# A change to a kernel

A Trainium2 kernel in Tile. Each change is traced through the code before it is run; then its result is given, and at the end why.

## The reference

~~~python
import math
import jax, jax.numpy as jnp
from jax import lax
import numpy as np
D_MODEL = 1024
BATCH = 1
SEQ = 1024
DEPTH = 1
CHUNK = 64
D_MIX = D_MODEL
SB_HEADS = 8
SB_HEAD_DIM = 64
D_SB = SB_HEADS * SB_HEAD_DIM
CONV_GROUPS = 8
D_CONV = D_MIX - D_SB
CONV_WIDTH = 3
D_FF = 2816
Q_BLOCK = 128
EPS = 1e-6
D_IN = 3 * D_SB + 3 * D_CONV
kernel_name = "hybrid_stickbreaking_shortconv_macaron"
def rmsnorm(x, g):
    xf = x.astype(jnp.float32)
    y = xf * lax.rsqrt(jnp.mean(xf * xf, axis=-1, keepdims=True) + EPS)
    return (y * g.astype(jnp.float32)).astype(x.dtype)
def swiglu(h, w_gate, w_up, w_down):
    return (jax.nn.silu(h @ w_gate) * (h @ w_up)) @ w_down
def stick_breaking_attention(q, k, v):
    b, h, s, d = q.shape
    n_blk = s // Q_BLOCK
    scale = 1.0 / math.sqrt(d)
    kf = k.astype(jnp.float32)
    vf = v.astype(jnp.float32)
    key_pos = jnp.arange(s)
    q_blocks = q.reshape(b, h, n_blk, Q_BLOCK, d).transpose(2, 0, 1, 3, 4)
    def one_block(args):
        q_blk, blk = args
        z = jnp.einsum('bhqd,bhkd->bhqk', q_blk.astype(jnp.float32), kf) * scale
        q_pos = blk * Q_BLOCK + jnp.arange(Q_BLOCK)
        strict = key_pos[None, :] < q_pos[:, None]
        log_beta = jax.nn.log_sigmoid(z)
        log_keep = jnp.where(strict, log_beta - z, 0.0)
        later = lax.cumsum(log_keep, axis=3, reverse=True) - log_keep
        a = jnp.where(strict, jnp.exp(log_beta + later), 0.0)
        return jnp.einsum('bhqk,bhkd->bhqd', a, vf)
    out = lax.map(one_block, (q_blocks, jnp.arange(n_blk)))
    return out.transpose(1, 2, 0, 3, 4).reshape(b, h, s, d).astype(q.dtype)
def short_conv_mixer(gate_b, gate_c, u, conv_w, conv_b):
    s = u.shape[1]
    xc = gate_c * u
    pad = jnp.pad(xc, ((0, 0), (CONV_WIDTH - 1, 0), (0, 0)))
    y = conv_b
    for i in range(CONV_WIDTH):
        y = y + pad[:, i:i + s, :] * conv_w[i]
    return gate_b * y
def hybrid_mixer(h, w_in, conv_w, conv_b, sb_out_norm, conv_out_norm, w_out):
    b, s, _ = h.shape
    proj = h @ w_in
    q, k, v, gate_b, gate_c, u = jnp.split(
        proj, [D_SB, 2 * D_SB, 3 * D_SB, 3 * D_SB + D_CONV, 3 * D_SB + 2 * D_CONV], axis=-1)
    def heads(t):
        return t.reshape(b, s, SB_HEADS, SB_HEAD_DIM).transpose(0, 2, 1, 3)
    y_sb = stick_breaking_attention(heads(q), heads(k), heads(v))
    y_sb = y_sb.transpose(0, 2, 1, 3).reshape(b, s, D_SB)
    y_conv = short_conv_mixer(gate_b, gate_c, u, conv_w, conv_b)
    y = jnp.concatenate([rmsnorm(y_sb, sb_out_norm), rmsnorm(y_conv, conv_out_norm)], axis=-1)
    return y @ w_out
def setup_inputs(seed: int = 0) -> dict:
    key = jax.random.key(seed)
    ks = jax.random.split(key, 20)
    def w(k, shape, fan_in):
        return jax.random.normal(k, shape, jnp.float32) * fan_in ** -0.5
    def gain(k, shape):
        return 1.0 + 0.02 * jax.random.normal(k, shape, jnp.float32)
    return {
        "x": jax.random.normal(ks[0], (BATCH, SEQ, D_MODEL), jnp.float32),
        "ffn1_norm": gain(ks[1], (DEPTH, D_MODEL)),
        "ffn1_w_gate": w(ks[2], (DEPTH, D_MODEL, D_FF), D_MODEL),
        "ffn1_w_up": w(ks[3], (DEPTH, D_MODEL, D_FF), D_MODEL),
        "ffn1_w_down": w(ks[4], (DEPTH, D_FF, D_MODEL), D_FF),
        "mix_norm": gain(ks[5], (DEPTH, D_MODEL)),
        "w_in": w(ks[6], (DEPTH, D_MODEL, D_IN), D_MODEL),
        "conv_w": w(ks[7], (DEPTH, CONV_WIDTH, D_CONV), CONV_WIDTH),
        "conv_b": 0.01 * jax.random.normal(ks[8], (DEPTH, D_CONV), jnp.float32),
        "sb_out_norm": gain(ks[9], (DEPTH, D_SB)),
        "conv_out_norm": gain(ks[10], (DEPTH, D_CONV)),
        "w_out": w(ks[11], (DEPTH, D_MIX, D_MODEL), D_MIX),
        "ffn2_norm": gain(ks[12], (DEPTH, D_MODEL)),
        "ffn2_w_gate": w(ks[13], (DEPTH, D_MODEL, D_FF), D_MODEL),
        "ffn2_w_up": w(ks[14], (DEPTH, D_MODEL, D_FF), D_MODEL),
        "ffn2_w_down": w(ks[15], (DEPTH, D_FF, D_MODEL), D_FF),
        "final_norm": gain(ks[16], (D_MODEL,)),
    }
def reference(x, ffn1_norm, ffn1_w_gate, ffn1_w_up, ffn1_w_down, mix_norm, w_in, conv_w, conv_b,
              sb_out_norm, conv_out_norm, w_out, ffn2_norm, ffn2_w_gate, ffn2_w_up, ffn2_w_down,
              final_norm):
    for l in range(DEPTH):
        x = x + 0.5 * swiglu(rmsnorm(x, ffn1_norm[l]), ffn1_w_gate[l], ffn1_w_up[l], ffn1_w_down[l])
        x = x + hybrid_mixer(rmsnorm(x, mix_norm[l]), w_in[l], conv_w[l], conv_b[l],
                             sb_out_norm[l], conv_out_norm[l], w_out[l])
        x = x + 0.5 * swiglu(rmsnorm(x, ffn2_norm[l]), ffn2_w_gate[l], ffn2_w_up[l], ffn2_w_down[l])
    return rmsnorm(x, final_norm)
_drawn_inputs = setup_inputs
def setup_inputs(seed=0):
    import zlib
    import numpy as np
    out = dict(_drawn_inputs(seed))
    spreads = {}
    factors = {'ffn1_norm': 5.002,
     'conv_b': 8.0,
     'sb_out_norm': 5.739,
     'conv_out_norm': 5.721,
     'ffn2_norm': 8.0,
     'final_norm': 2.855}
    for name, (base, spread) in spreads.items():
        noise = np.random.default_rng([zlib.crc32(name.encode()), seed]).standard_normal(out[name].shape)
        drawn = base * np.exp(spread * noise) if base else spread * noise
        out[name] = __import__('jax').numpy.asarray(drawn.astype(out[name].dtype))
    for name, factor in factors.items():
        out[name] = (out[name] * factor).astype(out[name].dtype)
    return out
~~~

## The kernel

This version passes the check below. Parts that the changes do not touch are left out, as marked.

~~~python
import heapq
import math
from contextlib import ExitStack
import concourse.bass as bass
import concourse.tile as tile
from concourse import mybir
from concourse.masks import make_identity
from concourse._compat import with_exitstack
F32 = mybir.dt.float32
F32R = mybir.dt.float32r
AF = mybir.ActivationFunctionType
ALU = mybir.AluOpType
PSUM = bass.MemoryType.PSUM
DRAM = bass.MemoryType.DRAM
P = 128
S = 1024
D = 1024
DFF = 2816
HEADS = 8
HD = 64
DSB = HEADS * HD
DCONV = 512
HALF = 512
EPS = 1e-6
NEG = -1.0e30
EXP_CAP = 2.0**43
STAGES = ((0, 0), (1, 0), (10, 4), (3, 1), (6, 2), (8, 3), (7, 2), (4, 1), (2, 0), (11, 5), (9, 3), (5, 1))
FILL = (0.769, 0.666, 0.641, 0.799)
FIRST, AHEAD = 16, 3
STRETCH = 3
@with_exitstack
def hybrid_block(ctx: ExitStack, tc: tile.TileContext, t: dict):
    nc = tc.nc
    NK = D // P
    NF = DFF // P
    const = ctx.enter_context(tc.tile_pool(name="const", bufs=1))
    sb = ctx.enter_context(tc.tile_pool(name="sb", bufs=1))
    ps = ctx.enter_context(tc.tile_pool(name="ps", bufs=1, space=PSUM))
    dr = ctx.enter_context(tc.tile_pool(name="dr", bufs=1, space=DRAM))
    uid = [0]
    def nm(s):
        uid[0] += 1
        return f"{s}_{uid[0]}"
    def s(dt=F32):
        return sb.tile([P, HALF], dt, name=nm("s"), tag="s", bufs=72)
    def w4(dt=F32R):
        return sb.tile([P, S], dt, name=nm("w"), tag="w", bufs=10)
    def bank():
        return ps.tile([P, HALF], F32, name=nm("ps"), tag="ps", bufs=8)
    def small(shape=(P, 4), dt=F32):
        return sb.tile(list(shape), dt, name=nm("sm"), tag="sm", bufs=16)
    pending, clock, seq = [], [0], [0]
    def after(n, fn, *args):
        seq[0] += 1
        heapq.heappush(pending, (clock[0] + n, seq[0], fn, args))
    def next_event():
        _, _, fn, args = heapq.heappop(pending)
        fn(*args)
    def need(have, key):
        while key not in have:
            next_event()
        return have[key]
    def mm(out, lhs, rhs, **kw):
        nc.tensor.matmul(out, lhs, rhs, **kw)
        clock[0] += 1
        while pending and pending[0][0] <= clock[0]:
            next_event()
    last_silu, last_scaled = [None], [None]
    def behind(inst, earlier):
        tc.add_manual_dep(inst.ins, earlier.ins.name,
                          mybir.DependencyInfo(mybir.DependencyClass.NoSync, mybir.DependencyReason.DATA),
                          reason="order of the queue")
    def f(ap):
        return ap.bitcast(F32)
    def exact(name, fill):
        raw = s()[:, :P]
        fill(raw)
        out = const.tile([P, P], F32R, name=name)
        return out, nc.vector.tensor_copy(out, raw)
    ones_r, _ = exact("ones_r", lambda a: nc.vector.memset(a, 1.0))
    ident_r, ident_done = exact("ident_r", lambda a: make_identity(nc, a))
    ident, ones = f(ident_r), f(ones_r)
    mhalf = const.tile([P, 4], F32, name="mhalf")
    nc.vector.memset(mhalf, -0.5)
    def tri(name, fill_ge, fill_lt):
        raw = s()[:, :P]
        nc.gpsimd.memset(raw, fill_ge)
        nc.gpsimd.affine_select(
            out=raw, in_=raw, compare_op=ALU.is_ge, fill=fill_lt, base=0,
            pattern=[[-1, P]], channel_multiplier=1,
        )
        out = const.tile([P, P], F32R, name=name)
        nc.vector.tensor_copy(out, raw)
        return out
# ... lines 95 to 97 left out
    for name, n in rows:
        part = int(name != "ffn1_norm")
        gcol[name] = part, g0.get(part, 0)
        g0[part] = g0.get(part, 0) + n
    def gains_in(part):
        raw = s()[: g0[part], :P]
        for name, n in rows:
            src = t[name]
            src = src.rearrange("l i (k p) -> (l i k) p", p=P) if name == "conv_w" else src.rearrange(
                "l (k p) -> (l k) p", p=P)
            if gcol[name][0] == part:
                at = gcol[name][1]
                nc.sync.dma_start(out=raw[at : at + n, :], in_=src)
        return raw
    def gains_turn(part, raw):
        n = g0[part]
        gains[part] = const.tile([P, n], F32, name=f"gains{part}")
        gp = bank()
        nc.tensor.transpose(out=gp[:, :n], in_=raw, identity=ident[:n, :n])
        inst = nc.vector.tensor_copy(gains[part], gp[:, :n])
        behind(inst, ident_done)
        return inst
    def gain(name, k):
        part, c = gcol[name]
        return gains[part][:, c + k : c + k + 1]
    def split(hi, lo, x):
        nc.scalar.copy(hi, x)
        nc.vector.tensor_tensor(out=lo, in0=x, in1=f(hi), op=ALU.subtract)
        return hi, lo
    def scaled_split(hi, lo, x, scale):
        last_scaled[0] = nc.scalar.activation(hi, x, AF.Identity, scale=scale)
        nc.vector.scalar_tensor_tensor(out=lo, in0=x, scalar=scale, in1=f(hi), op0=ALU.mult, op1=ALU.subtract)
        return hi, lo
    class Loads:
        def __init__(self):
            self.specs, self.raw = None, []
        def load(self):
            spec = next(self.specs, None)
            if spec is None:
                return
            raw = sb.tile([P, 2 * S], F32, name=nm("raw"), tag="raw", bufs=2)
            for c0, n, view, src in spec:
                nc.sync.dma_start(out=view(raw[:, c0 : c0 + n]), in_=src)
            self.raw.append((raw, max(c0 + n for c0, n, _, _ in spec)))
        def take(self):
            return self.raw.pop(0)
    L = Loads()
    class Stream:
        def __init__(self):
            self.left, self.ready = 0, []
        def prepare(self):
            if self.ready or not self.left:
                return
            self.left -= 1
            raw = L.take()[0][:, :S]
            self.ready.append(split(w4(), w4(), raw))
            L.load()
        def __call__(self, ahead=6):
            self.prepare()
            if ahead is not None:
                after(ahead, self.prepare)
            return self.ready.pop(0)
    W = Stream()
    def mm3(out, lhs, rhs, start, stop, **kw):
        mm(out, lhs[0], rhs[0], start=start, stop=False, **kw)
        yield
        mm(out, lhs[0], rhs[1], start=False, stop=False, **kw)
        yield
        mm(out, lhs[1], rhs[0], start=False, stop=stop, **kw)
        yield
    def wk(w, k):
        return (w[0][:, k * P : (k + 1) * P], w[1][:, k * P : (k + 1) * P])
# ... lines 170 to 182 left out
    def run(gen):
        for _ in gen:
            pass
    def hs(hf):
        return slice(hf * HALF, (hf + 1) * HALF)
    class Rms:
        def __init__(self, ntiles, stretch=1):
            self.stretch = stretch
            self.n, self.left, self.acc, self.res, self.then = ntiles * P, ntiles, None, {}, None
        def add(self, x):
            if self.acc is None:
                self.acc = s()
                nc.scalar.activation(self.acc, x, AF.Square)
            else:
                sq = s()
                nc.scalar.activation(sq, x, AF.Square)
                nc.vector.tensor_tensor(out=self.acc, in0=self.acc, in1=sq, op=ALU.add)
            self.left -= 1
            if not self.left:
                after(10 * self.stretch, self.sums)
        def sums(self):
            st = bank()
            for j in range(4):
                nc.tensor.matmul(st[:, j : j + 1], self.acc[:, j * P : (j + 1) * P], ones[:, 0:1],
                                 start=True, stop=True)
            after(4 * self.stretch, self.columns, st)
        def columns(self, st):
            col = self.res["col"] = rsqrt_mean(st[:, 0:4], 4, self.n)
            after(8 * self.stretch, self.diagonals, col)
        def diagonals(self, col):
# ... lines 213 to 219 left out
            nc.vector.tensor_copy(ch, col)
            nc.vector.tensor_tensor(out=cl, in0=col, in1=f(ch), op=ALU.subtract)
            dh, dl = s(F32R), s(F32R)
            for j in range(4):
# ... lines 224 to 226 left out
            after(8 * self.stretch, self.broadcast, dh, dl)
        def broadcast(self, dh, dl=None):
            o = bank()
            if dl is None:
                nc.tensor.matmul(o, ones, dh, start=True, stop=True)
            else:
                nc.tensor.matmul(o, ones_r, dh, start=True, stop=False)
                nc.tensor.matmul(o, ones_r, dl, start=False, stop=True)
            after(4 * self.stretch, self.rows, o)
        def rows(self, o):
            row = s()
            nc.scalar.copy(row, o)
            self.res["row"] = row
            if self.then:
                self.then(row)
    def rsqrt_mean(sums, n, nfeat):
        v = small()[:, :n]
        nc.vector.tensor_scalar(out=v, in0=sums, scalar1=1.0 / nfeat, scalar2=EPS, op0=ALU.mult, op1=ALU.add)
        r = small()[:, :n]
        nc.gpsimd.tensor_tensor(out=r, in0=v, in1=mhalf[:, :n], op=ALU.pow)
        return r
    def normed(x, g, rms, hi, lo):
        y = s()
        nc.vector.scalar_tensor_tensor(out=y, in0=x, scalar=g, in1=rms, op0=ALU.mult, op1=ALU.mult)
        return split(hi, lo, y)
    class Norm:
        def __init__(self, gname):
            self.gname, self.a, self.x = gname, {}, {}
            self.st = [Rms(NK), Rms(NK)]
        def feed(self, k, hf, src, x, delay=10):
            self.x[k, hf] = x
            self.a[k, hf] = scaled_split(s(F32R), s(F32R), src, gain(self.gname, k))
            after(delay, self.st[hf].add, x)
        def __call__(self, k, hf):
            return self.a[k, hf]
        def col(self, hf):
            return need(self.st[hf].res, "col")
        def row(self, hf):
            return need(self.st[hf].res, "row")
        def rescale(self, k, hf):
            normed(self.x.pop((k, hf)), gain(self.gname, k), self.row(hf), *self.a[k, hf])
    x_tiles = {}
    def xT(d, hf):
        if (d, hf) not in x_tiles:
            x_tiles[d, hf] = s()
        return x_tiles[d, hf]
    w_in, w_out = t["w_in"][0], t["w_out"][0]
    QCOL, KCOL, VCOL, BCOL, CCOL, UCOL = (i * DSB for i in range(6))
    NQ = NF // 2
    FACTORS = ("P2", "P1", "P3", "P6", "P7", "P5", "Q4")
    c_sp = [dr.tile([7, NQ, P, HALF], F32, name=f"c_sp{i}") for i in range(2)]
    UPTO = (2, 3, 3, 3, 5, 6, 6, 6, 8, 9, 9, 9) + (NQ,) * 4
    MADE = (21, 22, 25, 35, 42, 43, 46, 56, 63, 64, 67) + (7 * NQ,) * 5
    TURNS = [(i % 4, UPTO[i - 4] if i > 3 else 0, n) for i, n in enumerate(UPTO)]
    def part(c0, src, **kw):
        n = src.shape[0] // P
        c = src.shape[1]
        return c0, n * c, (lambda a: a.rearrange("p (k c) -> p k c", c=c)), src.rearrange("(k p) c -> p k c", p=P)
    def ffn_weights(i, pre, nstd):
        wg, wu, wd = (t[f"{pre}_w_{n}"][0] for n in ("gate", "up", "down"))
        for m in range(int(i == 0), nstd):
            for w in (wg, wu):
                yield [part(0, w[:, m * P : (m + 1) * P])]
        for m in range(nstd, NF):
            yield [part(j * S, w[:, m * P : (m + 1) * P]) for j, w in enumerate((wg, wu))]
        for j, (g, q0, q1) in enumerate(TURNS):
            if i:
                continue
            n = (q1 - q0) * P
            rows = wd[2 * q0 * P : 2 * q1 * P].rearrange("(k two p) c -> two p k c", two=2, p=P)
            yield [(b * n, n, (lambda a: a.rearrange("p (k c) -> p k c", c=P)),
                    rows[two, :, :, d * P : (d + 1) * P])
                   for b, (two, d) in enumerate(((1, g), (0, g), (1, g + 4), (0, g + 4)))]
        for q in range(NQ * i):
            yield [part(0, wd[2 * q * P : 2 * (q + 1) * P])]
    def mixer_weights():
        def columns(c0):
            return [part(0, w_in[:, c0 : c0 + P])]
        def pairs(p):
            for c0 in (QCOL, KCOL):
                yield columns(c0 + p * P)
        def gates(i):
            for c0 in (CCOL, UCOL):
                yield columns(c0 + i * P)
        for _ in range(2):
            for k in VORDER:
                yield [part(j * DSB, w_in[kk * P : (kk + 1) * P, VCOL : VCOL + DSB]) for j, kk in enumerate(k)]
        yield from pairs(0)
        for i in range(2):
            yield from gates(i)
            yield columns(BCOL + i * P)
            yield from pairs(i + 1)
        yield from gates(2)
        yield from pairs(3)
        yield from gates(3)
        for i in (2, 3):
            yield columns(BCOL + i * P)
        for k0 in (4, 4, 0):
            for c in range(4):
                yield [part(0, w_out[k0 * P : (k0 + 4) * P, c * 2 * P : (c + 1) * 2 * P])]
    VORDER = ((0, 4), (1, 5), (2, 6), (3, 7))
    STD = (3, 3)
    N_MIXER = 8 + 8 + 12 + 12
    def all_weights():
        yield from ffn_weights(0, "ffn1", STD[0])
        yield from mixer_weights()
        yield from ffn_weights(1, "ffn2", STD[1])
    L.specs = all_weights()
    def gated(g, act):
        o = [s(), s()]
        for hf in range(2):
            rms = act.row(hf)
            nc.vector.tensor_tensor(out=o[hf], in0=rms, in1=g[hf], op=ALU.mult)
            nc.scalar.activation(o[hf], o[hf], AF.Silu)
            nc.vector.tensor_tensor(out=o[hf], in0=o[hf], in1=rms, op=ALU.mult)
        return o
    def left(raw, n=HALF, late="P7"):
        a = {}
        def blk(i, m=1):
            return raw[:, i * n : (i + m) * n]
        def pair(dt=F32R):
            return w4(dt)[:, : 2 * n]
        def halves(hi, lo, *names):
            for i, name in enumerate(names):
                a[name] = (hi[:, i * n : (i + 1) * n], lo[:, i * n : (i + 1) * n])
        def two(ap):
            return ap.rearrange("p (n c) -> p n c", c=n)
        yield a
        halves(*split(pair(), pair(), blk(0, 2)), "P2", "P1")
        yield
        y = pair(F32)
        nc.vector.tensor_tensor(out=two(y), in0=two(blk(1, 2)), in1=blk(3).unsqueeze(1).to_broadcast([P, 2, n]),
                                op=ALU.add)
        nc.vector.tensor_tensor(out=blk(3), in0=y[:, :n], in1=blk(2), op=ALU.add)
        nc.vector.tensor_tensor(out=blk(0), in0=blk(3), in1=blk(0), op=ALU.add)
        yield
        def wide():
            hi, lo = pair(), pair()
            split(two(hi), two(lo), two(raw[:, : 4 * n])[:, 0::3])
            halves(hi, lo, "P3", "P6")
        def narrow():
            halves(*split(pair(), pair(), y), "P7", "P5")
        for step in (wide, narrow) if late == "P7" else (narrow, wide):
            step()
            yield
        a["Q4"] = split(s(F32R)[:, :n], s(F32R)[:, :n], blk(2))
        L.load()
        yield
    def left_back(g, q0, q1):
        a = {}
        n = (q1 - q0) * P
        def load(to, i):
            nc.sync.dma_start(out=to.rearrange("p (k c) -> p k c", c=P),
                              in_=c_sp[1][i, q0:q1, :, g * P : (g + 1) * P].rearrange("k p c -> p k c"))
        def begin(i):
            raw = w4(F32)[:, : 2 * n]
            for j in range(2):
                load(raw[:, j * n : (j + 1) * n], i + j)
            return raw
        yield a
        raw = begin(0)
        yield
        for i, after_it in ((0, 4), (4, 2), (2, 6)):
            now = raw
            if after_it < 6:
                raw = begin(after_it)
            else:
                raw = s()[:, :n]
                load(raw, 6)
            parts = split(w4()[:, : 2 * n], w4()[:, : 2 * n], now)
            for j in range(2):
                a[FACTORS[i + j]] = tuple(x[:, j * n : (j + 1) * n] for x in parts)
            yield
        a["Q4"] = split(s(F32R)[:, :n], s(F32R)[:, :n], raw)
        yield
    def right(x, y):
        b = {}
        yield b
        def parts(name, tiles):
            b[name] = [split(s(F32R), s(F32R), a) for a in tiles]
        def comb(out, i, j, op):
            nc.vector.tensor_tensor(out=out, in0=i, in1=j, op=op)
            return out
        def four(k0, hf):
            return [y(k0 + i, hf) for i in range(4)]
        b11 = four(4, 0)
        parts("P1", b11)
        yield
        b21 = four(0, 0)
        parts("P2", b21)
        yield
        b22, b12 = four(0, 1), four(4, 1)
        yield
        t3 = [comb(s(), b22[i], b12[i], ALU.subtract) for i in range(4)]
        parts("P7", t3)
        yield
        t1 = [comb(b11[i], b11[i], b12[i], ALU.subtract) for i in range(4)]
        parts("P5", t1)
        yield
        t2 = [comb(b12[i], t1[i], b22[i], ALU.add) for i in range(4)]
        parts("P6", t2)
        yield
        parts("Q4", [comb(b21[i], t2[i], b21[i], ALU.subtract) for i in range(4)])
        yield
        parts("P3", b22)
        yield
    BANK = {"P1": 0, "P2": 0, "P6": 1, "P7": 2, "Q4": 2, "P5": 3, "P3": 3}
    FEW, ALL = ("P1", "P6", "P2", "P7", "P5", "Q4", "P3"), ("P1", "P2", "P7", "P5", "P6", "Q4", "P3")
    class Blocks:
        def __init__(self, a, b, n):
            self.a, self.b, self.n, self.o, self.done = a, b, n, {}, set()
        def product(self, name):
            i = BANK[name]
            first = i not in self.o
            if first:
                self.o[i] = bank()
            o = self.o[i]
            for k in range(self.n):
                run(mm3(o, wk(self.a[name], k), self.b(name, k), first and k == 0,
                        k == self.n - 1 and name in ("P2", "P6", "Q4", "P3"), skip_group_check=True))
            self.done.add(name)
            return o
        def complete(self, name, *names):
            return name in names and set(names) <= self.done
    class Unit(Blocks):
        def __init__(self, a, b, out):
            super().__init__(a, lambda name, k: b[name][k], 4)
            self.out = out
        def do(self, name):
            o = self.product(name)
            if name == "P1":
                self.p1 = s()
                nc.scalar.copy(self.p1, o)
            if name == "P2":
                self.s0 = s()
                last_silu[0] = nc.scalar.activation(self.s0, o, AF.Silu)
            if name == "P6":
                self.u2 = self.p1
                nc.vector.tensor_tensor(out=self.u2, in0=self.p1, in1=o, op=ALU.subtract)
            if self.complete(name, "P6", "P7"):
                self.u3 = s()
                nc.vector.tensor_tensor(out=self.u3, in0=self.u2, in1=self.o[2], op=ALU.add)
            if self.complete(name, "P6", "P7", "P5"):
                nc.vector.tensor_tensor(out=self.u3, in0=self.u3, in1=self.o[3], op=ALU.add)
            if name == "Q4":
                u = s()
                nc.vector.tensor_tensor(out=u, in0=self.u2, in1=o, op=ALU.add)
                self.store(0, u, self.s0)
            if name == "P3":
                nc.vector.tensor_tensor(out=self.u2, in0=self.u2, in1=o, op=ALU.add)
                last_silu[0] = nc.scalar.activation(self.u2, self.u2, AF.Silu)
                self.store(1, self.u3, self.u2)
        def store(self, hf, u, g):
            nc.vector.scalar_tensor_tensor(out=u, in0=u, scalar=-0.5, in1=g, op0=ALU.mult, op1=ALU.mult)
            self.out(hf, u)
    class Aside:
        def __init__(self, i):
            self.sp, self.op = c_sp[i], ALU.add if i else ALU.subtract
            self.names = (("P1", "P5", "P2", "P3", "P7", "P6", "Q4"), ("P1", "P7", "P2", "Q4", "P5", "P6", "P3"))[i]
            self.raw = 0, 2, 3, (1 if i else None)
            self.even = {}
        def put(self, j, i, x):
            nc.gpsimd.dma_start(out=self.sp[FACTORS.index(self.names[i]), j], in_=x)
        def comb(self, out, x, y, op):
            nc.vector.tensor_tensor(out=out, in0=x, in1=y, op=op)
            return out
        def take(self, m, hf, x):
            j, odd = divmod(m, 2)
            if not odd:
                if not hf:
                    self.e0 = x
                    self.put(j, 0, x)
                else:
                    self.e1 = x
                    self.t1 = self.comb(s(), self.e0, x, self.op)
                    self.put(j, 1, self.t1)
            elif not hf:
                self.o0 = x
                self.put(j, 2, x)
            else:
                self.put(j, 3, x)
                t2 = self.comb(s(), self.t1, x, ALU.add)
                self.put(j, 5, t2)
                t3 = self.comb(self.e1, x, self.e1, self.op)
                self.put(j, 4, t3)
                t4 = self.comb(s(), t2, self.o0, self.op)
                self.put(j, 6, t4)
        def __call__(self, m):
            return lambda hf, x: self.take(m, hf, x)
    def gate_up(i, act, started, nstd):
        out = Aside(i)
        def hidden(m, o, u):
            for hf in range(2):
                nc.vector.scalar_tensor_tensor(out=o[hf], in0=o[hf], scalar=0.5, in1=u[hf], op0=ALU.mult,
                                               op1=ALU.mult)
                out.take(m, hf, o[hf])
        def normed_in_place(k, hf):
            x = act.x[k, hf]
            nc.vector.scalar_tensor_tensor(out=x, in0=x, scalar=gain(act.gname, k), in1=act.row(hf),
                                           op0=ALU.mult, op1=ALU.mult)
            return x
        rights = right(act.x, normed_in_place)
        b = next(rights)
        for m in range(nstd):
            if m == 0 and started:
                continue
            ahead = m == nstd - 1
            g, u = [bank(), bank()], [bank(), bank()]
            run(both(g, W(), NK, act))
            if m == 1 and started:
                hidden(0, gated(started[0], act), started[1])
            o = gated(g, act)
            if ahead:
                next(rights)
            run(both(u, W(), NK, act))
            hidden(m, o, u)
            if ahead:
                next(rights)
                next(rights)
        preps = [left(L.take()[0]) for _ in range(2)]
        units = [Unit(next(p), b, out(nstd + j)) for j, p in enumerate(preps)]
        for p in preps:
            next(p)
        for name in ALL:
            if name not in b:
                next(rights)
            for p in preps:
                next(p, None)
            for u in units:
                u.do(name)
        act.x.clear()
        x_tiles.clear()
        prep = left(L.take()[0])
        a = next(prep)
        run(prep)
        for m in range(nstd + 2, NF):
            unit = Unit(a, b, out(m))
            if m + 1 < NF:
                prep = left(L.take()[0])
                a = next(prep)
            else:
                prep = iter(())
                makers[i] = Prep(i)
                makers[i].begin(0)
            for n, name in enumerate(FEW):
                unit.do(name)
                next(prep, None)
                if i in makers:
                    makers[i].step()
                    makers[i].upto(UPTO[0] * (n + 1))
            run(prep)
        makers[i].end()
    ring, lefts = {}, {}
    ORDER = ("P1", "P7", "P5", "P6", "P2", "Q4", "P3")
    def rights_back(ahead=4):
        todo = [(q, name) for q in range(NQ) for name in ORDER]
        raws = []
        def load():
            q, name = todo[len(raws)]
            raws.append(s())
            nc.sync.dma_start(out=raws[-1], in_=c_sp[0][FACTORS.index(name), q])
        for i, (q, name) in enumerate(todo):
            while len(raws) < min(len(todo), i + ahead):
                load()
            ring.setdefault(q, {})[name] = split(s(F32R), s(F32R), raws[i])
            yield
    def rights_rows():
        def done(name, x):
            b[name] = split(s(F32R), s(F32R), x)
        def comb(out, x, y, op):
            nc.vector.tensor_tensor(out=out, in0=x, in1=y, op=op)
            return out
        for q in range(NQ):
            b = ring[q] = {}
            raw, _ = L.take()
            b11, b12, b21, b22 = (raw[:, i * HALF : (i + 1) * HALF] for i in range(4))
            done("P1", b11)
            comb(b11, b11, b12, ALU.subtract)
            yield
            done("P7", comb(b12, b22, b12, ALU.subtract))
            yield
            done("P5", b11)
            yield
            done("P6", comb(b11, b11, b22, ALU.add))
            yield
            done("P2", b21)
            comb(b21, b11, b21, ALU.subtract)
            yield
            done("Q4", b21)
            yield
            done("P3", b22)
            L.load()
            yield
    class Prep:
        def __init__(self, i):
            self.i, self.made, self.lefts = i, 0, iter(())
            self.rights = rights_rows() if i else rights_back()
        def upto(self, n):
            while self.made < n:
                next(self.rights)
                self.made += 1
        def begin(self, j):
            if j < len(TURNS):
                g, q0, q1 = TURNS[j]
                self.lefts = left_back(g, q0, q1) if self.i else left(L.take()[0], (q1 - q0) * P, "P3")
                lefts[j] = next(self.lefts)
        def step(self):
            next(self.lefts, None)
        def end(self):
            run(self.lefts)
    makers = {}
    class Turn(Blocks):
        kept = {}
        def __init__(self, j, acc, tiles):
            self.g, q0, q1 = TURNS[j]
            super().__init__(lefts[j], lambda name, k: ring[q0 + k][name], q1 - q0)
            self.first, self.last = q0 == 0, q1 == NQ
            self.acc, self.tiles = acc, tiles
        def add(self, i, hf, x):
            nc.gpsimd.dma_start(out=self.acc(self.g + 4 * i, hf), in_=x, accum_op=ALU.add)
        def do(self, name, ready):
            o = self.product(name)
            if name == "P1":
                if self.first:
                    self.kept[self.g] = s()
                    nc.scalar.copy(self.kept[self.g], o)
                else:
                    u = self.kept[self.g]
                    nc.vector.tensor_tensor(out=u, in0=u, in1=o, op=ALU.add)
            if name == "P6":
                u = self.kept[self.g]
                nc.vector.tensor_tensor(out=u, in0=u, in1=o, op=ALU.subtract)
            if self.last:
                self.end(name, o, ready)
                return
            if name == "P2":
                x = s()
                nc.scalar.copy(x, o)
                self.add(0, 0, x)
            if name == "P7":
                self.p7 = s()
                nc.scalar.activation(self.p7, o, AF.Copy, scale=-1.0)
            if name == "P5":
                nc.vector.tensor_tensor(out=self.p7, in0=self.p7, in1=o, op=ALU.subtract)
                self.add(1, 1, self.p7)
            if name == "Q4":
                x = s()
                nc.scalar.activation(x, o, AF.Copy, scale=-1.0)
                self.add(1, 0, x)
            if name == "P3":
                x = s()
                nc.scalar.copy(x, o)
                self.add(0, 1, x)
        def end(self, name, o, ready):
            x = lambda i, hf: self.tiles(self.g + 4 * i, hf)
            def comb(t, y, op):
                nc.vector.tensor_tensor(out=t, in0=t, in1=y, op=op)
            if name == "P6":
                u = self.kept.pop(self.g)
                comb(x(1, 1), u, ALU.subtract)
                ready(self.g + 4, 1)
                comb(x(1, 0), u, ALU.subtract)
                comb(x(0, 1), u, ALU.add)
            if name == "P2":
                comb(x(0, 0), o, ALU.add)
                ready(self.g, 0)
            if name in ("P7", "P5"):
                comb(x(1, 1), o, ALU.subtract)
            if name == "Q4":
                comb(x(1, 0), o, ALU.subtract)
                ready(self.g + 4, 0)
            if name == "P3":
                comb(x(0, 1), o, ALU.add)
                ready(self.g, 1)
    def down(i, acc, tiles, back, ready):
        prep = makers.pop(i)
        for j in range(len(TURNS)):
            k = j + 1
            prep.begin(k)
            if len(TURNS) - 4 <= k < len(TURNS):
                for hf in range(2):
                    back(k % 4, hf)
                    back(k % 4 + 4, hf)
            turn = Turn(j, acc, tiles)
            made = MADE[j - 1] if j else 7 * UPTO[0]
            for n, name in enumerate(ORDER):
                turn.do(name, ready)
                prep.step()
                prep.upto(made + (MADE[j] - made) * (n + 1) // 7)
            prep.end()
        ring.clear()
        lefts.clear()
    x_in = t["x"][0]
    x_sp = [dr.tile([NK, P, S], F32, name=f"x_sp{i}") for i in range(2)]
    act0 = Norm("ffn1_norm")
    xr = {}
    def rows_in(hf, c):
        for j in range(2):
            xr[hf, c, j] = s().rearrange("p (j c) -> p j c", j=2)
            nc.sync.dma_start(out=xr[hf, c, j], in_=x_in[hf * HALF + j * 2 * P : hf * HALF + (j + 1) * 2 * P,
                                                         c * 2 * P : (c + 1) * 2 * P].rearrange("(j p) c -> p j c", p=P))
    def turn(k, hf):
        tp = bank()
        for j in range(4):
            last = nc.tensor.transpose(out=tp[:, j * P : (j + 1) * P],
                                       in_=xr[hf, k // 2, j // 2][:, j % 2, (k % 2) * P : (k % 2 + 1) * P],
                                       identity=ident)
        x = xT(k, hf)
        act0.feed(k, hf, tp, x, 45 if hf else 50)
        (nc.scalar.copy if k % 2 else nc.vector.tensor_copy)(x, tp)
        nc.gpsimd.dma_start(out=x_sp[0][k][:, hs(hf)], in_=x)
        return last
    w0 = [(t[f"ffn1_w_{n}"][0][:, :P], w4(F32), w4(), w4()) for n in ("gate", "up")]
    def w0_in(part):
        for src, raw, _, _ in w0:
            nc.sync.dma_start(out=raw[:, hs(part)].rearrange("p (k c) -> p k c", c=P),
                              in_=src[hs(part)].rearrange("(k p) c -> p k c", p=P))
    def w0_split(i, part):
        _, raw, hi, lo = w0[i]
        inst = nc.scalar.copy(hi[:, hs(part)], raw[:, hs(part)])
        if part:
            behind(inst, last_scaled[0])
        behind(nc.vector.tensor_tensor(out=lo[:, hs(part)], in0=raw[:, hs(part)], in1=f(hi)[:, hs(part)],
                                       op=ALU.subtract), first_done[0])
    first = gains_in(0)
    rows_in(0, 0)
# ... lines 753 to 755 left out
    for hf, c in ((0, 2), (0, 3), (1, 0), (1, 1), (1, 2), (1, 3)):
        rows_in(hf, c)
    L.load()
    L.load()
    others = gains_in(1)
    idle = bank()
    def warm(n, earlier=None):
        for _ in range(n):
            inst = nc.tensor.matmul(idle[:, :P], ones, ones, start=True, stop=True)
            if earlier is not None:
                behind(inst, earlier)
    warm(7)
# ... lines 768 to 774 left out
    warm(2, turn(*turns.pop(0)))
    W.left = 2 * (STD[0] - 1)
    for k in range(NK):
        for o, w in ((g[0], wg), (u[0], wu)):
# ... lines 779 to 791 left out
    def x_back(d, hf):
        nc.sync.dma_start(out=xT(d, hf), in_=x_sp[0][d][:, hs(hf)])
    def to_mixer(d, hf):
        x = xT(d, hf)
        if hf:
            later.append((d, hf, x, x))
        else:
            act1.feed(d, hf, x, x)
        nc.gpsimd.dma_start(out=x_sp[1][d][:, hs(hf)], in_=x)
    later = []
    down(0, lambda d, hf: x_sp[0][d][:, hs(hf)], xT, x_back, to_mixer)
    table_set = nc.scalar.preload_act_table_set("natural_log_exp_and_others")
    behind(table_set, last_silu[0])
# ... lines 805 to 808 left out
    W.left = N_MIXER + 2 * STD[1]
    for hf in range(2):
# ... lines 811 to 834 left out
    y_sp = dr.tile([8, P, S], F32, name="y_sp")
    qk = {}
    def proj(w, hf, o):
        o.append(bank())
        for k in range(NK):
            yield from mm3(o[-1], wk(w, k), act1(k, hf), k == 0, k == NK - 1)
# ... lines 841 to 844 left out
        for hf in range(2):
# ... lines 846 to 856 left out
        for hf in range(2):
# ... lines 858 to 866 left out
    r_sp = dr.tile([NK, P, S], F32, name="r_sp")
    def to_rows(hf, i):
        for j in range(4):
            tp = bank()
            for q in range(4):
                nc.tensor.transpose(out=tp[:, q * P : (q + 1) * P], in_=xT(4 * i + q, hf)[:, j * P : (j + 1) * P],
                                    identity=ident)
            r = s()
            nc.scalar.copy(r, tp)
            nc.gpsimd.dma_start(out=r_sp[4 * hf + j][:, hs(i)], in_=r)
# ... lines 877 to 885 left out
        def scaled(i, rms):
            out = (s(F32R), s(F32R))
            g = gain("conv_out_norm" if k0 else "sb_out_norm", i)
            nc.vector.scalar_tensor_tensor(out=y[i], in0=y[i], scalar=g, in1=rms, op0=ALU.mult, op1=ALU.mult)
            yn[k0 + i, hf] = split(*out, y[i])
        def then(rms):
            for i in range(4):
                after(4 * i * STRETCH, scaled, i, rms)
        st.then = then
        return st
    def x_load(hf):
        for d in range(NK):
            nc.sync.dma_start(out=xT(d, hf), in_=x_sp[1][d][:, hs(hf)])
# ... lines 899 to 916 left out
    def conv_in(i):
# ... lines 918 to 920 left out
        for hf in range(2):
# ... lines 922 to 926 left out
        for hf in range(2):
            o = []
            yield from proj(w, hf, o)
            xc.append(sb.tile([P, HALF + 2], F32, name=nm("xc"), tag="xc", bufs=2))
# ... lines 931 to 939 left out
    def conv_out(w, i, hf):
        o = []
        yield from proj(w, hf, o)
        y = conv_y[i][hf]
        nc.vector.tensor_tensor(out=y, in0=y, in1=o[0], op=ALU.mult)
        if i < 2:
            nc.sync.dma_start(out=y_sp[4 + i][:, hs(hf)], in_=y)
    def conv(i):
        yield from conv_in(i)
        w = W()
        for hf in range(2):
            yield from conv_out(w, i, hf)
# ... lines 952 to 954 left out
        for hf in range(2):
# ... lines 956 to 966 left out
    def last_norm():
        last_y.append(group_norm(0, 1, {3: last_y[0]}))
    last_y = [None]
    def unit(head, hf, b, prev, y):
# ... lines 971 to 977 left out
        def mmu(out, lhs, rhs, start=False, stop=False):
            mm(out, lhs, rhs, start=start, stop=stop, skip_group_check=True)
        def scores():
            kst, qh, ql = qk[head]
            z = u["z"] = bank()
            kb = kst[b // 4][:, b % 4 * P : (b % 4 + 1) * P]
            mmu(z[:, cols], kb, qh[hf][:, cols], start=True)
            if diag:
                mmu(z[:, c0:c1], ident_r, negm)
            mmu(z[:, cols], kb, ql[hf][:, cols], stop=True)
        def exp_z():
            u["s"] = s()
            behind(nc.scalar.activation(u["s"][:, cols], u["z"][:, cols], AF.Exp), table_set)
        def cap():
            sc = u["s"][:, cols]
            nc.vector.tensor_scalar(out=sc, in0=sc, scalar1=EXP_CAP, scalar2=None, op0=ALU.min)
        def log():
            sc = u["s"][:, cols]
            nc.scalar.activation(sc, sc, AF.Ln, bias=1.0)
        def softplus():
            sc = u["s"][:, cols]
            nc.vector.tensor_tensor(out=sc, in0=sc, in1=u["z"][:, cols], op=ALU.max)
        def add_later():
            if prev is not None:
                sc = u["s"][:, c1:]
                nc.vector.tensor_tensor(out=sc, in0=sc, in1=prev["s"][:, c1:], op=ALU.add)
        def sum_hi():
            u["sh"] = s(F32R)
            nc.scalar.copy(u["sh"][:, cols], u["s"][:, cols])
        def sum_lo():
            u["sl"] = s(F32R)
            nc.vector.tensor_tensor(out=u["sl"][:, cols], in0=u["s"][:, cols], in1=f(u["sh"])[:, cols],
                                    op=ALU.subtract)
        def minus_sum():
            z = u["z"]
            if prev is not None:
                mmu(z[:, c1:], ntric, prev["sh"][:, c1:])
                mmu(z[:, c1:], ntric, prev["sl"][:, c1:])
            mmu(z[:, cols], ntri, u["sh"][:, cols])
            mmu(z[:, cols], ntri, u["sl"][:, cols], stop=True)
        def weights():
            u["ah"] = s(F32R)
            nc.scalar.activation(u["ah"][:, cols], u["z"][:, cols], AF.Exp)
            nc.scalar.activation(u["z"][:, cols], u["z"][:, cols], AF.Exp)
        def weights_lo():
            u["al"] = s(F32R)
            nc.vector.tensor_tensor(out=u["al"][:, cols], in0=u["z"][:, cols], in1=f(u["ah"])[:, cols],
                                    op=ALU.subtract)
# ... lines 1026 to 1048 left out
        for head, hf in ((2 * p, 0), (2 * p, 1), (2 * p + 1, 0), (2 * p + 1, 1)) if p < 3 else (
                (6, 0), (7, 0), (6, 1), (7, 1)):
# ... lines 1051 to 1058 left out
    done = 0
    def pump(n):
        nonlocal done
        while n > 0 and done < len(fill):
            if next(fill[done], fill) is fill:
                done += 1
            else:
                n -= 1
# ... lines 1067 to 1094 left out
    def rows_back(tt, hf):
        rows[tt, hf] = s()
        nc.sync.dma_start(out=rows[tt, hf], in_=r_sp[tt][:, hs(hf)])
# ... lines 1098 to 1117 left out
        for hf in range(2):
# ... lines 1119 to 1125 left out
_INS = ["x", "ffn1_norm", "ffn1_w_gate", "ffn1_w_up", "ffn1_w_down", "mix_norm", "w_in", "conv_w", "conv_b",
        "sb_out_norm", "conv_out_norm", "w_out", "ffn2_norm", "ffn2_w_gate", "ffn2_w_up", "ffn2_w_down",
        "final_norm"]
def kernel(**inputs):
# ... lines 1130 to 1136 left out
    for name in _INS:
        a = _np.ascontiguousarray(inputs[name])
        arrays[f"in_{name}"] = a
        t[name] = nc.dram_tensor(f"in_{name}", a.shape, _mybir.dt.from_np(a.dtype), kind="ExternalInput").ap()
    t["out"] = nc.dram_tensor("out_y", (1, S, D), _mybir.dt.float32, kind="ExternalOutput").ap()
# ... lines 1142 to 1146 left out
~~~

## The check

Each version is built for the chip and then run in the instruction-level simulator with its race detector on. The run must end, and the outputs must be finite and agree with the reference within bounds. A version can fail by a data race, a semaphore race, a deadlock, NaN or inf, wrong values, a read of memory that it has not written, or a refusal by the build. The simulator fills memory that was never written with NaN and refuses most reads of bytes that still belong to an earlier tile. Tile gives a tile its slot at its first write; tiles of one tag take their slots in the order in which the code first writes them, while other ready work may be reordered; a deadlock over slots is found when the kernel is built.

## Change 1, to the kernel above

~~~diff
--- before.py
+++ after.py
@@ -275,6 +275,7 @@
     NQ = NF // 2
     FACTORS = ("P2", "P1", "P3", "P6", "P7", "P5", "Q4")
     c_sp = [dr.tile([7, NQ, P, HALF], F32, name=f"c_sp{i}") for i in range(2)]
+    l_sp = dr.tile([4, 4, P, NQ, P], F32, name="l_sp")
     UPTO = (2, 3, 3, 3, 5, 6, 6, 6, 8, 9, 9, 9) + (NQ,) * 4
     MADE = (21, 22, 25, 35, 42, 43, 46, 56, 63, 64, 67) + (7 * NQ,) * 5
     TURNS = [(i % 4, UPTO[i - 4] if i > 3 else 0, n) for i, n in enumerate(UPTO)]
@@ -290,15 +291,15 @@
         for m in range(nstd, NF):
             yield [part(j * S, w[:, m * P : (m + 1) * P]) for j, w in enumerate((wg, wu))]
         for j, (g, q0, q1) in enumerate(TURNS):
+            n = (q1 - q0) * P
             if i:
+                yield [(b * n, n, (lambda a: a.rearrange("p (k c) -> p k c", c=P)), l_sp[b, g, :, q0:q1, :])
+                       for b in range(4)]
                 continue
-            n = (q1 - q0) * P
             rows = wd[2 * q0 * P : 2 * q1 * P].rearrange("(k two p) c -> two p k c", two=2, p=P)
             yield [(b * n, n, (lambda a: a.rearrange("p (k c) -> p k c", c=P)),
                     rows[two, :, :, d * P : (d + 1) * P])
                    for b, (two, d) in enumerate(((1, g), (0, g), (1, g + 4), (0, g + 4)))]
-        for q in range(NQ * i):
-            yield [part(0, wd[2 * q * P : 2 * (q + 1) * P])]
     def mixer_weights():
         def columns(c0):
             return [part(0, w_in[:, c0 : c0 + P])]
@@ -372,33 +373,6 @@
         a["Q4"] = split(s(F32R)[:, :n], s(F32R)[:, :n], blk(2))
         L.load()
         yield
-    def left_back(g, q0, q1):
-        a = {}
-        n = (q1 - q0) * P
-        def load(to, i):
-            nc.sync.dma_start(out=to.rearrange("p (k c) -> p k c", c=P),
-                              in_=c_sp[1][i, q0:q1, :, g * P : (g + 1) * P].rearrange("k p c -> p k c"))
-        def begin(i):
-            raw = w4(F32)[:, : 2 * n]
-            for j in range(2):
-                load(raw[:, j * n : (j + 1) * n], i + j)
-            return raw
-        yield a
-        raw = begin(0)
-        yield
-        for i, after_it in ((0, 4), (4, 2), (2, 6)):
-            now = raw
-            if after_it < 6:
-                raw = begin(after_it)
-            else:
-                raw = s()[:, :n]
-                load(raw, 6)
-            parts = split(w4()[:, : 2 * n], w4()[:, : 2 * n], now)
-            for j in range(2):
-                a[FACTORS[i + j]] = tuple(x[:, j * n : (j + 1) * n] for x in parts)
-            yield
-        a["Q4"] = split(s(F32R)[:, :n], s(F32R)[:, :n], raw)
-        yield
     def right(x, y):
         b = {}
         yield b
@@ -479,26 +453,47 @@
         def store(self, hf, u, g):
             nc.vector.scalar_tensor_tensor(out=u, in0=u, scalar=-0.5, in1=g, op0=ALU.mult, op1=ALU.mult)
             self.out(hf, u)
+    wd2 = t["ffn2_w_down"][0]
     class Aside:
         def __init__(self, i):
-            self.sp, self.op = c_sp[i], ALU.add if i else ALU.subtract
-            self.names = (("P1", "P5", "P2", "P3", "P7", "P6", "Q4"), ("P1", "P7", "P2", "Q4", "P5", "P6", "P3"))[i]
-            self.raw = 0, 2, 3, (1 if i else None)
-            self.even = {}
+            self.part = i
+            self.names = ("P1", "P5", "P2", "P3", "P7", "P6", "Q4")
         def put(self, j, i, x):
-            nc.gpsimd.dma_start(out=self.sp[FACTORS.index(self.names[i]), j], in_=x)
+            nc.gpsimd.dma_start(out=c_sp[self.part][FACTORS.index(self.names[i]), j], in_=x)
         def comb(self, out, x, y, op):
             nc.vector.tensor_tensor(out=out, in0=x, in1=y, op=op)
             return out
+        def weights(self, j):
+            if not self.part or j >= NQ:
+                return
+            self.w = [s() for _ in range(4)]
+            for i in range(4):
+                nc.sync.dma_start(out=self.w[i], in_=wd2[(2 * j + i // 2) * P : (2 * j + i // 2 + 1) * P, hs(i % 2)])
+        def differences(self, j):
+            if not self.part or j >= NQ:
+                return
+            b11, b12, b21, b22 = self.w
+            t1 = self.comb(b11, b11, b12, ALU.subtract)
+            self.put(j, 1, t1)
+            t3 = self.comb(b12, b22, b12, ALU.subtract)
+            self.put(j, 4, t3)
+            t2 = self.comb(b22, t1, b22, ALU.add)
+            self.put(j, 5, t2)
+            t4 = self.comb(b21, t2, b21, ALU.subtract)
+            self.put(j, 6, t4)
         def take(self, m, hf, x):
             j, odd = divmod(m, 2)
+            if self.part:
+                nc.gpsimd.dma_start(out=l_sp[2 * hf + 1 - odd, :, :, j, :].rearrange("g p c -> p g c"),
+                                    in_=x.rearrange("p (g c) -> p g c", c=P))
+                return
             if not odd:
                 if not hf:
                     self.e0 = x
                     self.put(j, 0, x)
                 else:
                     self.e1 = x
-                    self.t1 = self.comb(s(), self.e0, x, self.op)
+                    self.t1 = self.comb(s(), self.e0, x, ALU.subtract)
                     self.put(j, 1, self.t1)
             elif not hf:
                 self.o0 = x
@@ -507,9 +502,9 @@
                 self.put(j, 3, x)
                 t2 = self.comb(s(), self.t1, x, ALU.add)
                 self.put(j, 5, t2)
-                t3 = self.comb(self.e1, x, self.e1, self.op)
+                t3 = self.comb(self.e1, x, self.e1, ALU.subtract)
                 self.put(j, 4, t3)
-                t4 = self.comb(s(), t2, self.o0, self.op)
+                t4 = self.comb(s(), t2, self.o0, ALU.subtract)
                 self.put(j, 6, t4)
         def __call__(self, m):
             return lambda hf, x: self.take(m, hf, x)
@@ -568,9 +563,14 @@
                 prep = iter(())
                 makers[i] = Prep(i)
                 makers[i].begin(0)
+            pair, odd = divmod(m - nstd - 2, 2)
             for n, name in enumerate(FEW):
                 unit.do(name)
                 next(prep, None)
+                if n == 0 and not odd:
+                    out.weights(pair)
+                if n == 5 and not odd:
+                    out.differences(pair)
                 if i in makers:
                     makers[i].step()
                     makers[i].upto(UPTO[0] * (n + 1))
@@ -578,49 +578,26 @@
         makers[i].end()
     ring, lefts = {}, {}
     ORDER = ("P1", "P7", "P5", "P6", "P2", "Q4", "P3")
-    def rights_back(ahead=4):
+    def rights_back(part, ahead=4):
         todo = [(q, name) for q in range(NQ) for name in ORDER]
         raws = []
         def load():
             q, name = todo[len(raws)]
             raws.append(s())
-            nc.sync.dma_start(out=raws[-1], in_=c_sp[0][FACTORS.index(name), q])
+            src = c_sp[part][FACTORS.index(name), q]
+            if part and name in ("P1", "P2", "P3"):
+                m = 2 * q + int(name != "P1")
+                src = wd2[m * P : (m + 1) * P, hs(int(name == "P3"))]
+            nc.sync.dma_start(out=raws[-1], in_=src)
         for i, (q, name) in enumerate(todo):
             while len(raws) < min(len(todo), i + ahead):
                 load()
             ring.setdefault(q, {})[name] = split(s(F32R), s(F32R), raws[i])
             yield
-    def rights_rows():
-        def done(name, x):
-            b[name] = split(s(F32R), s(F32R), x)
-        def comb(out, x, y, op):
-            nc.vector.tensor_tensor(out=out, in0=x, in1=y, op=op)
-            return out
-        for q in range(NQ):
-            b = ring[q] = {}
-            raw, _ = L.take()
-            b11, b12, b21, b22 = (raw[:, i * HALF : (i + 1) * HALF] for i in range(4))
-            done("P1", b11)
-            comb(b11, b11, b12, ALU.subtract)
-            yield
-            done("P7", comb(b12, b22, b12, ALU.subtract))
-            yield
-            done("P5", b11)
-            yield
-            done("P6", comb(b11, b11, b22, ALU.add))
-            yield
-            done("P2", b21)
-            comb(b21, b11, b21, ALU.subtract)
-            yield
-            done("Q4", b21)
-            yield
-            done("P3", b22)
-            L.load()
-            yield
     class Prep:
         def __init__(self, i):
             self.i, self.made, self.lefts = i, 0, iter(())
-            self.rights = rights_rows() if i else rights_back()
+            self.rights = rights_back(i)
         def upto(self, n):
             while self.made < n:
                 next(self.rights)
@@ -628,7 +605,7 @@
         def begin(self, j):
             if j < len(TURNS):
                 g, q0, q1 = TURNS[j]
-                self.lefts = left_back(g, q0, q1) if self.i else left(L.take()[0], (q1 - q0) * P, "P3")
+                self.lefts = left(L.take()[0], (q1 - q0) * P, "P3")
                 lefts[j] = next(self.lefts)
         def step(self):
             next(self.lefts, None)
~~~

### Trace

1. Inventory, in diff order.
 - New DRAM tile `l_sp` of shape [4, 4, 128, 11, 128], indexed (b, g, p, q, c).
 - `ffn_weights`: for `i` = 1 the 16 turns are loaded from `l_sp`. The 11 loads of `wd` rows go. Tag "raw".
 - `left_back` is removed (tags "w", "s", reads of `c_sp[1]`).
 - `Aside`: `wd2`, `weights`, `differences`; for part 1 `take` writes only `l_sp`. `c_sp[1]` now receives differences of weights. Tag "s", four tiles per pair.
 - The last loop of `gate_up` calls `out.weights(pair)` at n = 0 and `out.differences(pair)` at n = 5 of every second unit.
 - `rights_back(part)` replaces `rights_rows`; it reads `c_sp[part]` or `wd2`.
 - `Prep.begin` uses `left` for both parts.

2. Layout of `l_sp`. Does the index `2 * hf + 1 - odd` give the block order that `left` expects? The first FFN loads blocks as `((1, g), (0, g), (1, g + 4), (0, g + 4))`. Even m with hf 0 gives 1, odd with hf 0 gives 0, even with hf 1 gives 3, odd with hf 1 gives 2. Block 0 is odd rows and low half, block 1 even and low, block 2 odd and high, block 3 even and high: the same order. The write has shape [g 4, p 128, c 128] rearranged to "p g c", and `x` of [128, 512] gives [128, 4, 128]. The read `l_sp[b, g, :, q0:q1, :]` is [128, q1-q0, 128], equal to the view of `raw`. The largest turn has 3 pairs, n = 384, and 4 × 384 = 1536 columns of the 2048 in `raw`. Shapes agree.

3. Factors on the left. The removed `Aside(1)` stored P7 = e0+e1, P6 = P7+o1, P5 = o1+e1, P3 = P6+o0, Q4 = o1. `left` makes y = (blk1+blk3, blk2+blk3) as P7 and P5, then blk3 = y0+blk2 as P6, blk0 = blk3+blk0 as P3, and blk2 as Q4. With the blocks of step 2 these are the same five sums, so the arithmetic is kept.

4. Are the prefetches from `l_sp` issued in the program before their writers? Two `raw` tiles are ahead, and `left` ends with `L.load()`. Taking nstd = 3 from `STD`, the `left` for m = 20 runs during unit 19, and its fifth step loads turn 0: g = 0, q 0 to 1, which needs m = 0 to 3. Those were stored long before. Unit 20 issues turn 1 (q below 3, m up to 5), and unit 21 issues turn 2 (same range). Later turns are loaded in `down`, after m = 21 has been stored. Each read follows its writers in the trace, so Tile records the dependency on the DRAM tile. Takes also balance: `begin(0)` plus k = 1 to 15 makes 16, matching 16 specs.

5. Factors on the right. `self.w` holds b11 = rows 2j half 0, b12 = rows 2j half 1, b21 = rows 2j+1 half 0, b22 = rows 2j+1 half 1. `put` indices 1, 4, 5, 6 map through `names` to P5, P7, P6, Q4. The values are b11-b12, b22-b12, P5+b22 and P6-b21, the same as the removed `rights_rows`. `comb(b22, t1, b22, ALU.add)` and the others write in place over an identical pattern on one tile. In `rights_back`, P1 reads `wd2` rows 2q half 0, P2 rows 2q+1 half 0, and P3 rows 2q+1 half 1, so names and halves match.

6. Slots of tag "s" while the weight tiles live. The right operand has 7 × 4 × 2 = 56 tiles. At n = 4 there are also `p1`, `s0`, `u3`, two Q4 tiles of this unit, two of the next, and the four weight tiles: 67. At n = 5 `u` makes 68, below 72. Hidden tiles awaiting their DMA free without anything later in the code. The "w" and "raw" use in `down` is now that of the first FFN. No cycle is visible here.

7. Engines. The puts are plain fp32 copies from SBUF to DRAM issued by `nc.gpsimd`, and the weight loads are plain copies on `nc.sync`. The Trainium skill's page "DMA: Bandwidth & Descriptors" ties only transpose, cast and accumulate to one kind of issuer, so plain copies are allowed from either. The four subtracts and adds are VectorE operations on SBUF tiles. Nothing here is illegal.

8. Who writes every `c_sp[1]` block that `rights_back` reads? The reads cover `for q in range(NQ) for name in ORDER`, with NQ = 22 // 2 = 11, so q runs 0 to 10. For part 1 the names P7, P5, P6 and Q4 come from `c_sp[1]`. The only calls that write it sit in `for m in range(nstd + 2, NF)`:
 `pair, odd = divmod(m - nstd - 2, 2)`.
 With nstd = 3, first trips: m = 5 gives (0, 0), so j = 0 is loaded and combined. m = 6 gives (0, 1), no call. m = 7 gives (1, 0), so j = 1. Middle trip: m = 13 gives (4, 0), j = 4. Last trip: m = 21 gives 16, so (8, 0), j = 8. The loop then ends.
 Pairs 0 to 8 are written. Pairs 9 and 10 are not.

9. Could another line fill pairs 9 and 10? `take` returns early for part 1 after writing `l_sp`, so its `put` calls never run. `Unit.store` and `hidden` only reach `take`. `differences` has no other caller, and the diff adds none elsewhere. The guard `j >= NQ` never fires. The value of nstd passed by the left-out call does not rescue this either: even nstd = 0 gives m - 2 at most 19, hence pair at most 9, and pair 10 stays unwritten.

10. When is the gap met? Item 64 of `todo` is (9, "P7"), since 9 × 7 = 63 is (9, "P1"), which is taken from `wd2`. With `ahead=4`, the load of item 64 is issued when i = 61. `MADE[7]` is 56 and `MADE[8]` is 63, so this happens during turn 8 of the second `down`. The DMA copies `c_sp[1][FACTORS.index("P7"), 9]`, 128 × 512 floats of DRAM that nothing has written. Its tile has other written blocks, so the tile itself exists and the build has no evident ground to refuse. The memory is filled with NaN, and by the code the bytes are meant for `split` and the matmuls of the later turns.

11. Reads before that point. At m = 21 `upto` reaches 14 items plus three ahead, that is q = 2, written at m = 9. Pair 8 is put at n = 5 of m = 21 and read only in `down`, from item 56 on. These are ordered. `both` and `down`'s callers are partly left out and do not bear on step 8.

12. Weighing. Layout, algebra, prefetch order and slots hold. The missing pairs 9 and 10 are certain on every schedule: 17 loop trips serve 9 pairs where 11 are read. The forecast is a read of never-written DRAM in turn 8 of the second down projection. NaN downstream is its consequence, and the likeliest alternative label if the simulator reports only the value.

Verdict before the run: it reads memory that it has not written, or goes out of bounds (chance of passing: 3 in 100).

### Result

The version produced NaN or inf.

~~~text
NonfiniteError: c_sp1_80 has 65536 nan elements, 100%
~~~

## Trying a fix

Step 8 found it: `c_sp1_80` is `c_sp[1]`, and 65536 is 128 × 512, one whole block, 100% NaN. Steps 9 and 10 also hold. Eleven pairs must be written; taking one pair in every unit supplies them and uses the existing `j >= NQ` guard.

~~~diff
--- before.py
+++ after.py
@@ -564,11 +564,11 @@
                 makers[i] = Prep(i)
                 makers[i].begin(0)
-            pair, odd = divmod(m - nstd - 2, 2)
+            pair = m - nstd - 2
             for n, name in enumerate(FEW):
                 unit.do(name)
                 next(prep, None)
-                if n == 0 and not odd:
+                if n == 0:
                     out.weights(pair)
-                if n == 5 and not odd:
+                if n == 5:
                     out.differences(pair)
                 if i in makers:
~~~

With `nstd` likely 3, m = 5 to 15 writes pairs 0 to 10, before `rights_back` reads each; later units meet the guard. The four weight tiles now recur in successive units, but the peak of 68 in step 6 is per unit and stays below 72. The last unit loses its extra tiles. The remaining risk is slot pressure in the second `down`, where `rights_back` adds raw "s" tiles beside left-out callbacks. Chance of passing: 87 in 100.

The patched version passed the check.

The run confirms that writing all eleven pairs removes the NaN; the patched version was not run on a chip. The patch cures the fault: with `nstd` 3, inferred from `STD`, pairs 0 to 10 are written in units 5 to 15. It gives up the spacing of one pair per two units, so weight loads and differences bunch in successive units. The pass also answers the doubt over slots in the second `down`.

## Why change 1 failed

A scratch block must be written before it is read, and the checker's stated rule is that memory never written holds NaN. Before the change `rights_rows` made every factor on chip from whole weight rows, loaded for all `NQ` pairs by `for q in range(NQ * i)`, so no block of the second `down`'s right operand depended on a count of unit trips.

A chip would be harmed too (not run). By the code, leftover DRAM bytes would become matmul operands.

The trace in hindsight. The forecast was right in its cause. The report gives NaN at the load itself, which step 12 put second, behind the unwritten read; it is the same event. The deciding steps 8, 9 and 10 hold.

Step 6 leaves out the last unit, where ring tiles and the weight tiles of pair 8 coincide; its printed sums hold. In the patched version that unit makes no pair. The first run shows that the build accepted the program and that it got as far as this read. The pass of the patched version bears out the layout, order and algebra of steps 2 to 5, within the check's bounds. nstd 3 rested on `STD`, the call being left out.

To carry over. When production of scratch blocks is spread over loop trips, count the blocks made by the end of the last trip against the consumer's range, and check that the trip count suffices for the stride chosen.
